# A change to a kernel

A Trainium2 kernel in Tile. Each change is traced through the code before it is run; then its result is given, and at the end why.

## The inputs

From the reference program:

~~~python
D_MODEL = 1024
BATCH = 1
SEQ = 2048
DEPTH = 1
DEC_BATCH = 8
DEC_SEQ = 16
PAST_LEN = 256
CHUNK = 64
N_PREV_CHUNKS = 8
ATT_PAST = N_PREV_CHUNKS * CHUNK
BAND = ATT_PAST + CHUNK
D_MIX = D_MODEL
D_ATT = D_MIX // 2
ATT_HEADS = 8
ATT_HEAD_DIM = D_ATT // ATT_HEADS
D_CONV = D_MIX - D_ATT
CONV_WIDTH = 31
REL_CLIP = 128
N_MEM = 256
MEM_HEADS = 4
MEM_HEAD_DIM = D_MODEL // MEM_HEADS
D_FF = -(-8 * D_MODEL // (3 * 256)) * 256
D_IN = 3 * D_ATT + 2 * D_CONV
EPS = 1e-6
NEG_INF = -1e30
kernel_name = "hybrid_streaming_encoder_step"
_drawn_inputs = setup_inputs
def setup_inputs(seed: int = 0) -> dict:
    key = jax.random.key(seed)
    ks = iter(jax.random.split(key, 40))
    f32 = jnp.float32
    nrm = lambda shape, s: jax.random.normal(next(ks), shape, f32) * s
    gain = lambda shape: 1.0 + nrm(shape, 0.02)
    R = min(ATT_PAST, PAST_LEN)
    return {
        "x_prompt": nrm((BATCH, SEQ, D_MODEL), 1.0),
        "x_sample": nrm((DEC_BATCH, DEC_SEQ, D_MODEL), 1.0),
        "cache_att_k": nrm((DEPTH, DEC_BATCH, R, ATT_HEADS, ATT_HEAD_DIM), 1.0),
        "cache_att_v": nrm((DEPTH, DEC_BATCH, R, ATT_HEADS, ATT_HEAD_DIM), 1.0),
        "cache_conv": nrm((DEPTH, DEC_BATCH, CONV_WIDTH - 1, D_CONV), 0.5),
        "cache_mem_k": nrm((DEPTH, DEC_BATCH, N_MEM, MEM_HEADS, MEM_HEAD_DIM), 1.0),
        "cache_mem_v": nrm((DEPTH, DEC_BATCH, N_MEM, MEM_HEADS, MEM_HEAD_DIM), 1.0),
        "mem_prompt": nrm((BATCH, N_MEM, D_MODEL), 1.0),
        "g_mix_pre": gain((DEPTH, D_MODEL)),
        "g_mix_post": gain((DEPTH, D_MODEL)),
        "w_in": nrm((DEPTH, D_MODEL, D_IN), D_MODEL ** -0.5),
        "rel_bias": nrm((DEPTH, ATT_HEADS, 2 * REL_CLIP + 1), 0.1),
        "conv_w": nrm((DEPTH, CONV_WIDTH, D_CONV), CONV_WIDTH ** -0.5),
        "conv_b": nrm((DEPTH, D_CONV), 0.01),
        "cln_g": gain((DEPTH, D_CONV)),
        "cln_b": nrm((DEPTH, D_CONV), 0.01),
        "w_out": nrm((DEPTH, D_MIX, D_MODEL), D_MIX ** -0.5),
        "g_mem_pre": gain((DEPTH, D_MODEL)),
        "g_mem_post": gain((DEPTH, D_MODEL)),
        "g_mem_kv": gain((DEPTH, D_MODEL)),
        "w_mq": nrm((DEPTH, D_MODEL, D_MODEL), D_MODEL ** -0.5),
        "w_mk": nrm((DEPTH, D_MODEL, D_MODEL), D_MODEL ** -0.5),
        "w_mv": nrm((DEPTH, D_MODEL, D_MODEL), D_MODEL ** -0.5),
        "w_mo": nrm((DEPTH, D_MODEL, D_MODEL), D_MODEL ** -0.5),
        "g_ffn_pre": gain((DEPTH, D_MODEL)),
        "g_ffn_post": gain((DEPTH, D_MODEL)),
        "w_gate": nrm((DEPTH, D_MODEL, D_FF), D_MODEL ** -0.5),
        "w_up": nrm((DEPTH, D_MODEL, D_FF), D_MODEL ** -0.5),
        "w_down": nrm((DEPTH, D_FF, D_MODEL), D_FF ** -0.5),
    }
def setup_inputs(seed=0):
    import zlib
    import numpy as np
    out = dict(_drawn_inputs(seed))
    spreads = {}
    factors = {'g_mix_pre': 2.788,
     'g_mix_post': 3.61,
     'rel_bias': 5.07,
     'conv_b': 3.786,
     'cln_g': 3.196,
     'cln_b': 6.872,
     'g_mem_pre': 4.542,
     'g_mem_post': 13.574,
     'g_mem_kv': 2.837,
     'g_ffn_pre': 11.198,
     'g_ffn_post': 22.425}
    for name, (base, spread) in spreads.items():
        noise = np.random.default_rng([zlib.crc32(name.encode()), seed]).standard_normal(out[name].shape)
        drawn = base * np.exp(spread * noise) if base else spread * noise
        out[name] = __import__('jax').numpy.asarray(drawn.astype(out[name].dtype))
    for name, factor in factors.items():
        out[name] = (out[name] * factor).astype(out[name].dtype)
    return out
~~~

## The kernel

This version passes the check below. Parts that the changes do not touch are left out, as marked.

~~~python
from contextlib import ExitStack
from itertools import islice
import concourse.bass as bass
import concourse.tile as tile
from concourse import mybir
from concourse.masks import make_identity
F32 = mybir.dt.float32
F32R = mybir.dt.float32r
BF16 = mybir.dt.bfloat16
AF = mybir.ActivationFunctionType
ALU = mybir.AluOpType
AX = mybir.AxisListType
PSUM = bass.MemoryType.PSUM
DRAM = bass.MemoryType.DRAM
P = 128
D = 1024
KC = D // P
NPT = 16
S_TILE = 16
H = 8
DH = 64
MH = 4
NM = 256
# ... lines 24 to 27 left out
DEC_S = 16
PAST = 256
EPS = 1e-6
NEG = -1e30
# ... lines 32 to 36 left out
SLAST = NPT * (H - 1) + 4
# ... lines 38 to 42 left out
GROUPS = [[[0, 1, 2], [3, 4, 5]], [[6, 7, 8], [9, 10, 11]], [[12, 13, 14], [15, S_TILE]]]
# ... lines 44 to 66 left out
class Region:
    def __init__(self):
        self.tags = {}
    def lay(self, arena, start, *entries):
        off = int(start * 256)
        for tag, kb, bufs in entries:
            step = -(-int(kb * 256) // 8) * 8
            self.tags[tag] = [[arena.find(off + i * step) for i in range(bufs)], step, 0]
            off += step * bufs
        return self
    def at(self, tag, kb, *places):
        self.tags[tag] = [[arena.find(int(o * 256)) for arena, offs in places for o in offs], int(kb * 256), 0]
        return self
    def tile(self, shape, dt, tag):
        entry = self.tags[tag]
        places, step, i = entry
        entry[2] = i + 1
        words = 1
        for d in shape[1:]:
            words *= d
        if dt == BF16:
            words //= 2
        assert words <= step, (tag, words, step)
        arena, off = places[i % len(places)]
        assert off + words <= arena.ap.shape[1], (tag, off, words)
        ap = arena.ap[:shape[0], off:off + words]
        if dt != arena.ap.dtype:
            ap = ap.bitcast(dt)
        if len(shape) > 2:
            names = "abcde"[:len(shape) - 1]
            ap = ap.rearrange("p (%s) -> p %s" % (" ".join(names), " ".join(names)),
                              **{c: d for c, d in zip(names[1:], shape[2:])})
        return ap
# ... lines 100 to 106 left out
class Build:
# ... lines 108 to 128 left out
    def early(self, ctx):
        phases = self.phases
        inner = ctx.enter_context(ExitStack())
        fa, fb = self.fa, self.fb = self.flex(ctx, (8192, F32)), self.flex(inner, (4096, F32))
        sbF, sbR, ps = self.sbF, self.sbR, self.ps
        self.w = Region().lay(sbF, 0, ("wf", 4, 3)).lay(sbR, 72, ("wh", 4, 4), ("wl", 4, 4))
# ... lines 135 to 151 stand in the diff
            self.phase_proj()
        if "att" not in phases:
            return
        self.kept = Region().lay(sbF, 0, ("attT", 32, 1), ("sums", 0.5, 1), ("attS", 2, 1))
        self.attT = self.t(self.kept, [P, 4, NPT * P], F32, "attT")
        self.sums = self.t(self.kept, [P, NPT, H], F32, "sums")
# ... lines 158 to 162 left out
    def nm(self, s):
        self.n += 1
        return f"{s}_{self.n}"
# ... lines 166 to 171 left out
    def t(self, pool, shape, dt, tag, bufs=None):
        if isinstance(pool, Region):
            return pool.tile(shape, dt, tag)
        kw = {} if bufs is None else {"bufs": bufs}
        return pool.tile(shape, dt, tag=tag, name=self.nm(tag), **kw)
# ... lines 177 to 180 left out
    def setup(self):
# ... lines 182 to 185 left out
        sb, ps = enter("sb"), enter("ps", space=PSUM)
        self.sbF = Arena(sb.tile([P, 13120], F32, tag="f", name="sbf"))
        sbr = Arena(sb.tile([P, 22528], F32R, tag="r", name="sbr"))
        self.xctx = ExitStack()
        sx = self.xctx.enter_context(self.tc.tile_pool(name=self.nm("sx"), bufs=1))
        self.sbR = Joined(sbr, Arena(sx.tile([P, 5120], F32R, tag="x", name="sbx")))
        self.ps = Arena(ps.tile([P, 4096], F32, tag="p", name="psb"))
# ... lines 193 to 198 left out
        self.qs = [self.dram(f"qs{i}", [2, P, NPT * P]) for i in range(4)]
        self.ks = [self.dram(f"ks{i}", [2, P, NPT * P]) for i in range(4)]
        self.vs = [self.dram(f"vs{i}", [P, 4, NPT, P]) for i in range(2)]
        self.cs = [self.dram(f"cs{i}", [P, 4 * P]) for i in range(NPT + 1)]
        self.x1 = [self.dram(f"x1_{i}", [P, D]) for i in range(NPT + 1)]
        self.x2 = [self.dram(f"x2_{i}", [P, D]) for i in range(NPT + 1)]
# ... lines 205 to 207 left out
    def bias_tables(self, pool):
        nc, A = self.nc, self.A
        fb = self.t(pool, [H, 768], F32, "fb")
        rv = self.t(pool, [H, 256], F32, "rv")
        nc.sync.dma_start(rv[:, :], A["rel_rev"])
        nc.vector.memset(fb[:, :511], 0.0)
        nc.vector.tensor_scalar(fb[:, :511], fb[:, :511], rv[:, 0:1], None, ALU.add)
        nc.vector.tensor_copy(fb[:, 511:767], rv[:, :])
        fd = self.t(self.dpool, [H, 768], F32, "fd")
        nc.sync.dma_start(fd[:, :767], fb[:, :767])
        yield
        toep = self.t(self.dpool, [H, P, 5 * P], F32, "toep")
        f0 = fd[0, :]
        nc.gpsimd.dma_start(toep[:, :, :], bass.AP(f0.tensor, f0.offset + 127, [[768, H], [-1, P], [1, 5 * P]]))
        self.toep = [toep[h] for h in range(H)]
    def rows(self, name, t):
        A = self.A
# ... lines 225 to 227 left out
    def wload(self, src, hi=None, lo=None):
# ... lines 229 to 239 left out
        nc.tensor.matmul(ps, lh, rh, start=start, stop=False, **kw)
        nc.tensor.matmul(ps, lh, rl, start=False, stop=False, **kw)
        nc.tensor.matmul(ps, ll, rh, start=False, stop=stop, **kw)
    def mm3h(self, y, lh, ll, rh, rl, start, stop):
        nc = self.nc
        for x, (l, r) in enumerate(((lh, rh), (lh, rl), (ll, rh))):
# ... lines 246 to 268 left out
        ps = self.t(pspool, [P, KC, P], F32, tag)
# ... lines 270 to 273 left out
    def prenorm_halves(self, pool, pspool, xt, gbc, hi, lo):
# ... lines 275 to 277 left out
        for k0 in range(0, KC, 4):
# ... lines 279 to 281 left out
            sl = slice(k0, k0 + 4)
            nc.scalar.copy(hi[:, sl, :], ps[:, :, :])
            nc.vector.tensor_tensor(lo[:, sl, :], ps[:, :, :], hi[:, sl, :].bitcast(F32), ALU.subtract)
    def postnorm(self, pool, y, xt, gbc, dst, dma=None, bufs=2):
# ... lines 286 to 290 left out
        nc.gpsimd.dma_start(dst, o[:, :])
    def finish(self, pool, y, xt, gbc, dst, parts, engine):
        nc = self.nc
        cols = [slice(x * D // parts, (x + 1) * D // parts) for x in range(parts)]
# ... lines 295 to 297 left out
        for x, c in enumerate(cols):
            nc.scalar.activation(junk[:, c], y[:, c], AF.Square, accum_out=ss[:, x:x + 1])
            engine.tensor_tensor(yg[:, c], y[:, c], gbc[:, c], ALU.mult)
# ... lines 301 to 303 left out
        for c in cols:
            nc.vector.scalar_tensor_tensor(xt[:, c], yg[:, c], r[:, :], xt[:, c], ALU.mult, ALU.add)
            nc.sync.dma_start(dst[:, c], xt[:, c])
# ... lines 307 to 310 left out
    def phase_mem(self):
        nc, A = self.nc, self.A
        fa, fb = self.fa, self.fb
        pool = (Region().lay(self.sbF, 26, ("xt", 4, 2), ("gbc", 4, 1), ("yf", 1, 3), ("fb", 3, 1), ("rv", 1, 1))
                .lay(self.sbF, 24, ("junk", 2, 1)).lay(fb, 0, ("f1o", 8, 2))
                .lay(fa, 0, ("f2o", 8, 2), ("ot", 4, 2), ("ss", 0.03125, 6), ("rstd", 0.03125, 6))
                .lay(self.sbR, 24, ("mh", 8, 1), ("ml", 8, 1), ("yh", 8, 2), ("yl", 8, 2)))
# ... lines 318 to 331 left out
        for which, wn, on in ((0, "w_mk", "new_mem_k_prompt"), (1, "w_mv", "new_mem_v_prompt")):
# ... lines 333 to 335 left out
            ot = [self.t(pool, [P, D], F32, "ot", 2) for _ in range(2)]
# ... lines 337 to 343 left out
            for j in range(KC):
                wh, wl = self.wload(A[wn][j])
                ps = self.t(ps_mm, [P, 512], F32, "mm")
                for k in range(KC):
                    c = slice(k * P, (k + 1) * P)
# ... lines 349 to 360 left out
            if which == 0:
                for h in range(MH):
                    ws = [self.wload(A["w_mqT"][2 * h + c]) for c in range(2)]
                    fo = self.t(pool, [P, KC, NM], F32, "f1o", 2)
                    for ic in range(KC):
                        ps = self.t(ps_mm, [P, 512], F32, "mm")
                        cc = slice(ic * P, (ic + 1) * P)
# ... lines 368 to 373 left out
            else:
                for h in range(MH):
                    ws = [self.wload(A["w_mo"][2 * h + c]) for c in range(2)]
                    fo = self.t(pool, [P, 2, D], F32, "f2o", 2)
                    for kb in range(2):
                        for o in range(2):
                            ps = self.t(ps_mm, [P, 512], F32, "mm")
                            oc = slice(o * 512, (o + 1) * 512)
                            kk = slice(kb * P, (kb + 1) * P)
# ... lines 383 to 387 left out
        for _ in tables:
            pass
    def phase_proj(self):
        nc, A = self.nc, self.A
# ... lines 392 to 398 stand in the diff
        cvec = self.t(pool, [P, 3, 4], F32, "cvec", 1)
        nc.sync.dma_start(cvec[:, 0, :], A["conv_b"])
        nc.sync.dma_start(cvec[:, 1, :], A["cln_g"])
        nc.sync.dma_start(cvec[:, 2, :], A["cln_b"])
        nc.vector.tensor_scalar(cwt[:, :, :], cwt[:, :, :], 0.5, None, ALU.mult)
        half = self.t(pool, [P, 2, 4], F32, "half", 1)
        nc.vector.tensor_scalar(half[:, :, :], cvec[:, 1:3, :], 0.5, None, ALU.mult)
        us = self.t(pool, [P, 4, DEC_B, HALO + DEC_S], F32, "us")
        def conv_halo():
            for i in range(2):
                cc = self.t(pool, [P, D], F32, "xt", 2)
                nc.sync.dma_start(cc[:120, :512], A["cache_conv"][i * 120:(i + 1) * 120, :])
                pt = self.t(ps_tr, [P, 4, P], F32, "tr")
                for j in range(4):
                    nc.tensor.transpose(pt[:, j, :120], cc[:120, j * P:(j + 1) * P], self.ident[:120, :120])
                for j in range(4):
# ... lines 415 to 422 stand in the diff
                nc.sync.dma_start(xt[:, :], self.rows("x", t))
                self.prenorm_halves(pool, ps_tr, xt, gbc, hh[:, :, i * P:(i + 1) * P], hl[:, :, i * P:(i + 1) * P])
            return hh, hl, len(sub) * P, sum(1 for t in sub if t != S_TILE) * P
        def project(blk, hsub):
            hh, hl, n, _ = hsub
            wh, wl = blk
            ps = self.t(ps_mm, [P, 512], F32, "mm")
            for k in range(KC):
                c = slice(k * P, (k + 1) * P)
                self.mm3(ps[:, :n], wh[:, c], wl[:, c], hh[:, k, :n], hl[:, k, :n], k == 0, k == KC - 1)
            return ps
        self.nsub = 0
# ... lines 435 to 446 left out
        def tick():
            for x, q in enumerate((vq, pq)):
# ... lines 449 to 459 left out
        def conv_pool(o, src, j, shape):
            nc.scalar.activation(o, src(0), AF.Identity, scale=cwt[:, j, 0:1], bias=cvec[:, 0, j:j + 1])
            for w in range(1, CW):
                yield
                tmp = self.t(pool, [P, 6 * P], F32, "ctmp", 2)
# ... lines 465 to 467 left out
        def conv_norm(t, cts, off):
# ... lines 469 to 484 left out
            for j in range(4):
                nc.scalar.activation(z[:, j, :], pz[:, j, :], AF.Identity, scale=half[:, 0, j:j + 1],
                                     bias=half[:, 1, j:j + 1])
# ... lines 488 to 499 left out
        def pairs(tiles, cts, first=0):
            norms = [conv_norm(t, cts, (first + x) * P) for x, t in enumerate(tiles)]
# ... lines 502 to 506 left out
        for gi, subs in enumerate(GROUPS):
            last = gi == len(GROUPS) - 1
            tiles = [t for s in subs for t in s]
            npr = sum(1 for t in tiles if t != S_TILE)
# ... lines 511 to 516 stand in the diff
                ut = self.t(pool, [P, HALO + 6 * P], F32, "ut", 6)
                if gi == 0:
                    nc.gpsimd.memset(ut[:, :HALO], 0.0)
                else:
                    nc.gpsimd.tensor_copy(ut[:, :HALO], prev_u[0][j][:, prev_u[1]:prev_u[1] + HALO])
# ... lines 522 to 525 left out
                for hsub in hs:
                    _, _, n, npc = hsub
# ... lines 528 to 533 left out
                    nc.vector.scalar_tensor_tensor(ut[:, HALO + off:HALO + off + npc], sg[:, :npc], 1.0, pv[:, :npc],
                                                   ALU.add, ALU.mult)
                    if npc < n:
                        nc.vector.scalar_tensor_tensor(us[:, j, :, HALO:],
                                                       sg[:, npc:n].rearrange("p (s w) -> p s w", w=DEC_S), 1.0,
                                                       pv[:, npc:n].rearrange("p (s w) -> p s w", w=DEC_S),
                                                       ALU.add, ALU.mult)
                    off += npc
# ... lines 542 to 544 left out
                if j < 3 or last:
# ... lines 546 to 550 left out
                if npr < len(tiles):
# ... lines 552 to 555 left out
            x_ = "x" if last else ""
            if last:
                vq += pairs(tiles[:-1], cts)
            for cg in range(2):
                wv = [self.wload(A["w_v"][cg, kh]) for kh in range(2)]
                for hsub, sub in zip(hs, subs):
                    hh, hl, _, _ = hsub
                    for i, t in enumerate(sub):
                        ps = self.t(ps_mm, [P, 512], F32, "mm")
                        tc_ = slice(i * P, (i + 1) * P)
                        for k in range(KC):
                            wh, wl = wv[k // 4]
                            c = slice((k % 4) * 256, (k % 4 + 1) * 256)
                            self.mm3(ps[:, :256], hh[:, k, tc_], hl[:, k, tc_], wh[:, c], wl[:, c], k == 0, k == KC - 1)
                        tick()
                        if t >= 12:
                            vo = self.t(pool, [P, 256], F32, "vo")
                            nc.scalar.copy(vo[:, :], ps[:, :256])
                            if t == S_TILE:
                                nc.sync.dma_start(self.vsamp[:, cg * 256:(cg + 1) * 256], vo[:, :])
                                nc.sync.dma_start(
                                    A["new_att_v_sample"][:, PAST - DEC_S:, cg * 256:(cg + 1) * 256], vo[:, :])
                            else:
                                nc.sync.dma_start(
                                    A["new_att_v_prompt"][(t - 12) * P:(t - 11) * P, cg * 256:(cg + 1) * 256], vo[:, :])
                        if t != S_TILE:
                            vv = self.t(pool, [P, 4, P], F32R, "vv", 2)
                            src = ps[:, :256].rearrange("p (h d) -> p h d", d=DH)
                            nc.scalar.copy(vv[:, :, :DH], src)
                            nc.vector.tensor_tensor(vv[:, :, DH:], src, vv[:, :, :DH].bitcast(F32), ALU.subtract)
                            nc.sync.dma_start(self.vs[cg][:, :, t, :], vv[:, :, :].bitcast(F32))
            if not last:
                nxt = [norm_sub(GROUPS[gi + 1][0])]
            if last:
# ... lines 590 to 596 left out
                for j in range(4):
                    uc = self.t(pool, [P, P], F32, "kx" + x_, 2)
# ... lines 599 to 602 left out
                nc.sync.dma_start(A["new_conv_sample"][:, HALO - DEC_S:, :],
                                  un[:, :, :].rearrange("p a b -> p (a b)"))
            def qk(which, j, blk, x):
                hsub, sub = hs[x], subs[x]
                dst = self.qs[j] if which == 0 else self.ks[j]
# ... lines 608 to 615 stand in the diff
                    nc.vector.scalar_tensor_tensor(sl[:, :npc], ps[:, :npc], 0.125,
                                                   sh[:, :npc].bitcast(F32), ALU.mult, ALU.subtract)
                    if npc < n:
                        nc.scalar.activation(self.qsamp[:, j, :], ps[:, npc:n], AF.Copy, scale=0.125)
                else:
                    nc.scalar.copy(sh[:, :npc], ps[:, :npc])
                    nc.vector.tensor_tensor(sl[:, :npc], ps[:, :npc], sh[:, :npc].bitcast(F32), ALU.subtract)
                    if npc < n:
                        nc.scalar.copy(self.ksamp[:, j, :], ps[:, npc:n])
                    for i, t in enumerate(sub):
                        if t < 12:
                            continue
                        kx = self.t(pool, [P, P], F32, "kx" + x_, 2)
                        nc.scalar.copy(kx[:, :], ps[:, i * P:(i + 1) * P])
                        pt = self.t(ps_tr, [P, 4, P], F32, "tr")
                        nc.tensor.transpose(pt[:, 0, :], kx[:, :], self.ident[:, :])
                        if j == 0:
                            kos[t] = self.t(pool, [P, 512], F32, "ko")
                        nc.scalar.copy(kos[t][:, j * P:(j + 1) * P], pt[:, 0, :])
                        if j < 3:
                            continue
                        if t == S_TILE:
# ... lines 638 to 650 stand in the diff
                    qk(w, 3, blks[w], x)
                if x == 0 and not last:
                    nxt.append(norm_sub(GROUPS[gi + 1][1]))
            if not last:
                vq += pq
                pq.clear()
                vq += pairs(tiles, cts)
            while pq:
                pump(pq, 1)
            if last:
                vq += pairs(tiles[-1:], cts, len(tiles) - 1)
        while vq:
# ... lines 663 to 682 stand in the diff
            nc.vector.tensor_tensor_reduce(out=z[:, :w], in0=ps, in1=bias, scale=-1.0, scalar=3e38,
                                           op0=ALU.add, op1=ALU.min, accum_out=nmx[:, :])
            nc.scalar.activation(z[:, :w], z[:, :w], AF.Exp, bias=nmx[:, :], scale=-1.0, accum_out=sm)
            return z
        def sample(s):
            kc = self.t(pool, [P, 2, 512], F32, "kc", 2)
            nc.sync.dma_start(kc[:, :, :], A["cache_att_k"][s].rearrange("(b p) d -> p b d", p=P))
            vc = self.t(pool, [P, 2, 512], F32, "vc", 2)
            nc.sync.dma_start(vc[:, :, :], A["cache_att_v"][s].rearrange("(b p) d -> p b d", p=P))
            vn = self.t(pool, [DEC_S, 512], F32, "vn", 2)
            nc.sync.dma_start(vn[:, :], self.vsamp[s * DEC_S:(s + 1) * DEC_S, :])
            yield
            kt = self.t(pool, [P, 4, PAST + DEC_S], F32, "kt", 1)
            for c2 in range(0, 4, 2):
                pt = self.t(ps_t, [P, 2, 2, P], F32, "t")
                for c in range(2):
                    for b in range(2):
                        cc = slice((c2 + c) * P, (c2 + c + 1) * P)
                        nc.tensor.transpose(pt[:, c, b, :], kc[:, b, cc], self.ident[:, :])
                nc.scalar.copy(kt[:, c2:c2 + 2, :PAST].rearrange("p c (b k) -> p c b k", k=P), pt[:, :, :, :])
                yield
            nc.gpsimd.tensor_copy(kt[:, :, PAST:], self.ksamp[:, :, s * DEC_S:(s + 1) * DEC_S])
            yield
            qb = qbds[s % 2]
            for o in range(2):
                rr = slice(o * DH, (o + 1) * DH)
                nc.vector.tensor_copy(qb[rr, :, o * DEC_S:(o + 1) * DEC_S],
                                      self.qsamp[rr, :, s * DEC_S:(s + 1) * DEC_S])
# ... lines 711 to 713 left out
            for c in range(4):
                nc.tensor.matmul(ps, qb[:, c * P:(c + 1) * P], kt[:, c, :], start=c == 0, stop=c == 3)
            sm = self.t(pool, [P, 1], F32, "sm", 2)
            z = softmax_band(ps, n, bs[:, :], sm[:, :])
            nc.vector.reciprocal(sm[:, :], sm[:, :])
            nc.gpsimd.tensor_scalar(z[:, :n], z[:, :n], sm[:, :], None, ALU.mult)
# ... lines 720 to 724 left out
            pp = self.t(pool, [P, 3, P], F32, "pp", 1)
            nc.scalar.copy(pp[:, :2, :], pt[:, :2, :])
            nc.scalar.copy(pp[:DEC_S, 2, :], pt[:DEC_S, 2, :])
            yield
            po = self.t(ps_o, [P, 4, 32], F32, "o")
            for c in range(4):
                cc, hc = slice(c * P, (c + 1) * P), slice(c * 32, (c + 1) * 32)
                for b in range(2):
                    nc.tensor.matmul(po[:, c, :], vc[:, b, cc], pp[:, b, hc], start=b == 0, stop=False)
                nc.tensor.matmul(po[:, c, :], vn[:, cc], pp[:DEC_S, 2, hc], start=False, stop=True)
# ... lines 735 to 756 stand in the diff
            nb = t - j0 + 1
            n = nb * P
            tq = slice(t * P, (t + 1) * P)
            ps = self.t(ps_s, [P, 8, P], F32, "s")
            a = 1 if nb == 5 else 0
            for lo, hi in ([(1, 4), (4, 6)] if nb == 5 else [(0, nb)]):
                kk = slice((j0 + lo - a) * P, (j0 + hi - a) * P)
                for x, kx in enumerate((k2, kl)):
                    nc.tensor.matmul(ps[:, lo:hi, :], q2[:, tq], kx[:, kk], start=x == 0, stop=x == 1)
            return softmax_band(ps[:, a:a + nb, :].rearrange("p a b -> p (a b)"), n, bt[:, W5 - n:], sm)
        def transp(zs, t, quad):
            if t % 4 == 0:
                quad = [self.t(pool, [P, 20, P], F32R, f"p{c}{t // 4 % 2}") for c in "hl"]
# ... lines 770 to 784 left out
        def values(h, hd, t, quad):
            v2 = hd[3]
# ... lines 787 to 789 left out
            for x, (src, j) in enumerate(ops):
                a, b = max(0, j - t), min(4, j + 5 - t)
                off = a * W5 + (j - t - a + 4) * P
                nc.tensor.matmul(po[:, a:b, :], v2[:, j, :],
                                 bass.AP(src.tensor, src.offset + off, [src.ap[0], [W5 - P, b - a], [1, P]]),
                                 start=x == 0, stop=x == len(ops) - 1, skip_group_check=True)
            tmp = self.t(pool, [DH, 4 * P], F32, "otmp", 2)
            nc.scalar.copy(tmp[:, :], po[DH:].rearrange("p a b -> p (a b)"))
            rr = slice((h % 2) * DH, (h % 2 + 1) * DH)
# ... lines 799 to 805 stand in the diff
        qbds = []
        for _ in range(2):
            qb = self.t(pool, [P, 4, P + 2 * DEC_S], F32, "qbd")
            nc.gpsimd.memset(qb[:, :, :], 0.0)
            qbds.append(qb)
# ... lines 811 to 814 left out
        LT = 4
        LV = 6
        for i in range(n + LV + 1):
            if i < n:
                h, t = units[i]
# ... lines 820 to 826 stand in the diff
                h, t = units[u]
                quads[u // 4] = transp({x: zq.get((h, x)) for x in range(t - t % 4, t + 1)}, t, quads.get(u // 4))
            u = i - LV
            if 0 <= u < n and u % 4 == 3:
                h, t = units[u]
                values(h, heads[h], t - 3, quads.pop(u // 4))
            if i % NPT and (i % 2 == 0 or i > SLAST):
                next(fill, None)
            if i == n - NPT:
                self.selectors()
            if i in WEIGH:
                for _ in self.weigh(WEIGH.index(i), ps_t, "t"):
                    pass
            if i in (n - 13, n - 11, n - 9, n - 7):
                next(self.wo_load)
# ... lines 842 to 848 stand in the diff
        nc.vector.tensor_copy(expand[:, :, :, :].rearrange("p a b d -> p (a b) d"),
                              eye[:, :].unsqueeze(2).to_broadcast([2 * H, H, DH]))
        self.expand = expand[:, :, :, :].rearrange("p a b d -> p a (b d)")
        self.rts = {}
    def weigh(self, t, ps, tag):
# ... lines 854 to 856 left out
        rs = self.t(pool, [P, 2, H], F32R, "rs", 2)
        nc.vector.tensor_copy(rs[:, 0, :], rc[:, :])
        nc.vector.tensor_tensor(rs[:, 1, :], rc[:, :], rs[:, 0, :].bitcast(F32), ALU.subtract)
        yield
        pt = self.t(ps, [P, 512], F32, tag)
        nc.tensor.transpose(pt[:2 * H, :P], rs[:, :, :].bitcast(F32).rearrange("p a h -> p (a h)"),
                            self.ident[:, :])
        self.rts[t] = self.t(pool, [2 * H, P], F32R, "rt")
        nc.scalar.copy(self.rts[t][:, :], pt[:2 * H, :P])
    def out_weights(self):
# ... lines 867 to 873 stand in the diff
            self.w, self.lo_engine = pool, nc.gpsimd if engine == "P" else nc.vector
            self.wo.append(self.wload(self.A["w_out"][k], hi, lo))
            if k == 3:
                pool.at("wf", 4, (self.sbF, [34.5, 38.5, 42.5]))
            yield
    def mixout(self, ctx):
        nc, A = self.nc, self.A
        sbF, sbR = self.sbF, self.sbR
        fr, ff = self.flex(ctx, (4096, F32R)), self.fa
        pool = (Region().lay(sbF, 34.5, ("wf", 4, 3), ("gbc", 4, 1))
                .at("ct", 2, (ff, [2, 10])).lay(ff, 0, ("an", 2, 1)).lay(ff, 5, ("po", 4, 1))
                .lay(ff, 12, ("junk", 2, 1), ("xt", 4, 2), ("sh", 4, 1), ("ss", 0.03125, 6), ("rstd", 0.03125, 6),
                     ("nmx", 0.03125, 1), ("sm", 0.03125, 1), ("ri", 0.03125, 1)).lay(ff, 28, ("sgain", 4, 1))
# ... lines 887 to 893 stand in the diff
        ws, self.w = self.wo, pool
        gbc = self.gain(pool, "g_mix_post", "gbc")
        def prep(t):
            ct = self.t(pool, [P, 4, P], F32, "ct", 2)
            nc.sync.dma_start(ct[:, :, :].rearrange("p a b -> p (a b)"), self.cs[t])
            if t == S_TILE:
                att = self.attS[:, :, :]
            else:
                rt = self.rts.pop(t)
                pt = self.t(ps_p, [P, 512], F32, "p")
                for j in range(4):
                    nc.tensor.matmul(pt[:, j * P:(j + 1) * P], self.expand[:, j, :], rt[:, :], start=True, stop=True)
# ... lines 906 to 911 left out
            for sl, src in ((slice(4, 8), ct[:, :, :]), (slice(0, 4), att)):
                nc.scalar.copy(mh[:, sl, :], src)
                nc.vector.tensor_tensor(ml[:, sl, :], src, mh[:, sl, :].bitcast(F32), ALU.subtract)
# ... lines 915 to 921 left out
        order = [S_TILE] + list(range(NPT))
# ... lines 923 to 927 left out
        for i, t in enumerate(order):
# ... lines 929 to 932 left out
            y = [self.t(ps_y, [P, 512], F32, "y")[:, :] for _ in range(2)]
# ... lines 934 to 941 left out
            for _ in pre:
# ... lines 943 to 946 left out
            cols = [slice(o * 512, (o + 1) * 512) for o in range(2)]
# ... lines 948 to 957 left out
        for _ in fill:
            pass
    def cross_sample(self, pool, ps_so, ps_p):
# ... lines 961 to 965 left out
        h = self.t(pool, [P, D], F32, "sh", 1)
# ... lines 967 to 971 left out
        def split(src):
            hi = self.t(pool, [P, D], F32R, "kvh")
            lo = self.t(pool, [P, D], F32R, "kvl")
# ... lines 975 to 981 left out
        def transposed(src, dst, scale=1.0):
            th = self.t(pool, [P, KC, P], F32R, "sTh", 1)
            tl = self.t(pool, [P, KC, P], F32R, "sTl", 1)
            for half in range(2):
                sl = slice(4 * half, 4 * half + 4)
                pt = self.t(ps_p, [P, 4, P], F32, "p")
                for k in range(4):
                    nc.tensor.transpose(pt[:, k, :], src(4 * half + k), self.ident[:, :])
                nc.scalar.activation(th[:, sl, :], pt[:, :, :], AF.Copy, scale=scale)
                nc.vector.scalar_tensor_tensor(tl[:, sl, :], pt[:, :, :], scale, th[:, sl, :].bitcast(F32),
                                               ALU.mult, ALU.subtract)
                yield
            dst += [th, tl]
# ... lines 995 to 1001 left out
        def places(s):
            own = s * DEC_S
            other = (own + 64) % P
            return [slice(o, o + DEC_S) for o in (own, other)]
# ... lines 1006 to 1008 left out
        def pad(s, T):
            if s >= 2:
                blank(s - 2)
            for c, src in zip(places(s), T):
# ... lines 1013 to 1017 left out
        def gather(dst, src, g):
            own, other = slice(g * 64, g * 64 + 64), slice(64 - g * 64, P - g * 64)
            nc.scalar.copy(dst[own], src[other])
            nc.vector.tensor_tensor(dst[own], dst[own], src[own], ALU.add)
        col = lambda x: lambda k: x[:, k * P:(k + 1) * P]
# ... lines 1023 to 1035 left out
        def keys(s, half):
# ... lines 1037 to 1039 left out
            kl = self.t(pool, [P, 4, NM], F32R, "kvl")
            for b in range(2):
                bs = slice(b * P, (b + 1) * P)
# ... lines 1043 to 1052 left out
        for x, (s, half) in enumerate(jobs):
            kh, kl = next(ahead)
# ... lines 1055 to 1069 left out
        nmx = self.t(pool, [P, MH], F32, "nmx", 1)
        nc.vector.tensor_reduce(nmx[:, :], z[:, :, :], axis=AX.X, op=ALU.max, negate=True)
        sm = self.t(pool, [P, MH], F32, "sm", 1)
# ... lines 1073 to 1111 left out
    def phase_cross(self, ctx):
        nc, A = self.nc, self.A
        sbF, sbR = self.sbF, self.sbR
        fr = Joined(*self.flex(ctx, *[(1024, F32R)] * 11))
# ... lines 1116 to 1129 left out
        def load(src, tag, engine=nc.vector):
# ... lines 1131 to 1137 left out
        def norm(t):
            xt = self.t(pool, [P, D], F32, "xt", 4)
            nc.sync.dma_start(xt[:, :], self.x1[t])
            hh = self.t(pool, [P, KC, P], F32R, "sh", 3)
            hl = self.t(pool, [P, KC, P], F32R, "sl", 3)
            self.prenorm(pool, ps_t, xt, gpre, hh[:, :, :], hl[:, :, :], tag="t", keep=True)
            return xt, hh, hl
        def scores(hh, hl, where="s"):
# ... lines 1146 to 1149 left out
            nmx = self.t(pool, [P, MH], F32, "nmx", 2)
            nc.vector.tensor_reduce(nmx[:, :], sv, axis=AX.X, op=ALU.max, negate=True)
            z = self.t(pool, [P, MH, NM], F32, "z", 2)
            sm = self.t(pool, [P, MH], F32, "sm", 2)
# ... lines 1154 to 1178 left out
        def natural(g, p):
# ... lines 1180 to 1183 left out
            dst = self.hn[g]
# ... lines 1185 to 1215 left out
        for t in range(NPT):
            pp = probs(z) if t < NPT - 1 else self.last_probs
# ... lines 1218 to 1231 left out
    def shift_caches(self, name, s):
        keep = PAST - DEC_S
        src = self.A["cache_att_" + name][s, DEC_S:, :]
        dst = self.A[f"new_att_{name}_sample"][s, :keep, :]
        order = [[512, keep], [PAST * 512, 2], [1, 512]]
        self.nc.sync.dma_start(bass.AP(dst.tensor, dst.offset, order), bass.AP(src.tensor, src.offset, order))
    def gate_up(self, ctx):
        nc, A = self.nc, self.A
        sbF, sbR = self.sbF, self.sbR
# ... lines 1241 to 1296 left out
        for g in range(3):
            n = sum(p[2] for p in PAIRS[g])
            for fp in range(NF // 2):
# ... lines 1300 to 1303 left out
                for x in range(2):
# ... lines 1305 to 1334 left out
                    dst = af[:, 0 if x == 0 else 2, :n]
# ... lines 1336 to 1343 left out
                    dst = af[:, 3 if x == 0 else 5, :n]
# ... lines 1345 to 1371 left out
    def down(self, ctx):
        nc, A = self.nc, self.A
        sbF, sbR = self.sbF, self.sbR
# ... lines 1375 to 1517 left out
def kernel(**inputs):
# ... lines 1519 to 1522 left out
    for name, a in layout(inputs).items():
        arrays[f"in_{name}_dram"] = a
        A[name] = nc.dram_tensor(f"in_{name}_dram", a.shape, mybir.dt.from_np(a.dtype), kind="ExternalInput").ap()
    for i, (name, shape, _) in enumerate(_OUTS):
        A[name] = nc.dram_tensor(f"out_{i}_dram", shape, F32, kind="ExternalOutput").ap()
# ... lines 1528 to 1531 left out
~~~

## The check

Each version is built for the chip and then run in the instruction-level simulator with its race detector on. The run must end, and the outputs must be finite and agree with the reference within bounds. A version can fail by a data race, a semaphore race, a deadlock, NaN or inf, wrong values, a read of memory that it has not written, or a refusal by the build. The simulator fills memory that was never written with NaN and refuses most reads of bytes that still belong to an earlier tile. Tile gives a tile its slot at its first write; tiles of one tag take their slots in the order in which the code first writes them, while other ready work may be reordered; a deadlock over slots is found when the kernel is built.

## Change 1, to the kernel above

~~~diff
--- before.py
+++ after.py
@@ -135,17 +135,19 @@
         self.psa = Region().lay(ps, 0, ("mm", 2, 4), ("tr", 4, 2))
         self.ap = (Region()
                    .lay(sbF, 12, ("gbc", 4, 1), ("xt", 4, 2), ("junk", 2, 1), ("ut", 3.1171875, 6))
-                   .lay(sbF, 12, ("qhx", 1.5, 2), ("qlx", 1.5, 2), ("kxx", 0.5, 2), ("vo", 1, 3), ("ko", 2, 5))
+                   .lay(sbF, 12, ("qkx", 3, 2), ("kxx", 0.5, 2), ("vo", 1, 3), ("ko", 2, 5))
                 .lay(sbF, 44.75, ("us", 5.75, 1), ("cwt", 0.484375, 1), ("cvec", 0.0625, 1), ("half", 0.0625, 1))
                    .lay(fb, 0, ("ct", 3, 5), ("bst", 0.03125, 2), ("bmv", 0.03125, 2), ("ss", 0.03125, 6),
                         ("rstd", 0.03125, 6))
                    .lay(fa, 0, ("xn", 2, 2), ("z", 2, 2), ("th", 2, 1), ("sg", 1.5, 2),
-                        ("ctmp", 3, 2), ("qh", 1.5, 2), ("ql", 1.5, 2), ("kx", 0.5, 2))
+                        ("ctmp", 3, 2), ("qk", 3, 2), ("kx", 0.5, 2))
                    .lay(sbR, 0, *[(f"h{c}{i}", 12, 1) for i in range(3) for c in "hl"])
+                   .lay(sbR, 56, ("hhz", 8, 1), ("hlz", 8, 1))
                    .lay(sbR, 104, ("vv", 2, 2)))
         smp = Region().lay(fa, 28, ("qsamp", 2, 1), ("ksamp", 2, 1))
         self.qsamp = self.t(smp, [P, 4, P], F32, "qsamp")
         self.ksamp = self.t(smp, [P, 4, P], F32, "ksamp")
+        self.att_pools()
         if "mem" in phases:
             self.phase_mem()
         if "proj" in phases:
@@ -392,7 +394,6 @@
         pool = self.ap
         ps_mm = ps_tr = Region().lay(self.ps, 0, ("mm", 2, 4), ("tr", 2, 2), ("ca", 4, 1))
         self.lo_engine = nc.gpsimd
-        big = [P, KC, 3 * P]
         gbc = self.gain(pool, "g_mix_pre", "gbc")
         cwt = self.t(pool, [P, 4, CW], F32, "cwt", 1)
         nc.sync.dma_start(cwt[:, :, :], A["conv_w"])
@@ -415,8 +416,8 @@
                     nc.scalar.activation(us[:, j, 4 * i:4 * i + 4, :HALO],
                                          pt[:, j, :120].rearrange("p (s w) -> p s w", w=HALO), AF.Copy, scale=2.0)
         def norm_sub(sub):
-            hh = self.t(pool, big, F32R, f"hh{self.nsub % 3}", 1)
-            hl = self.t(pool, big, F32R, f"hl{self.nsub % 3}", 1)
+            x = self.nsub % 3 if len(sub) == 3 else "z"
+            hh, hl = [self.t(pool, [P, KC, len(sub) * P], F32R, f"h{c}{x}", 1) for c in "hl"]
             self.nsub += 1
             for i, t in enumerate(sub):
                 xt = self.t(pool, [P, D], F32, "xt", 2)
@@ -511,6 +512,9 @@
             L = npr * P
             t0 = tiles[0]
             hs = nxt
+            if last:
+                first = self.head_tiles(0)
+                self.head_load(0, first, 0, t0)
             uts = []
             cts = []
             for j in range(4):
@@ -608,8 +612,8 @@
                 _, _, n, npc = hsub
                 ps = project(blk, hsub)
                 tick()
-                sh = self.t(pool, [P, 3 * P], F32R, "qh" + x_, 2)
-                sl = self.t(pool, [P, 3 * P], F32R, "ql" + x_, 2)
+                sp = self.t(pool, [P, 2, 3 * P], F32R, "qk" + x_, 2)
+                sh, sl = sp[:, 0, :], sp[:, 1, :]
                 col = t0 * P + (hs[0][3] if x else 0)
                 if which == 0:
                     nc.scalar.activation(sh[:, :npc], ps[:, :npc], AF.Copy, scale=0.125)
@@ -638,13 +642,16 @@
                             nc.sync.dma_start(A["new_att_k_sample"][:, PAST - DEC_S:, :], kos[t][:, :])
                         else:
                             nc.sync.dma_start(A["new_att_k_prompt"][(t - 12) * P:(t - 11) * P, :], kos[t][:, :])
-                nc.sync.dma_start(dst[0, :, col:col + npc], sh[:, :npc].bitcast(F32))
-                nc.sync.dma_start(dst[1, :, col:col + npc], sl[:, :npc].bitcast(F32))
+                nc.sync.dma_start(dst[:, :, col:col + npc].rearrange("c p n -> p c n"),
+                                  sp[:, :, :npc].bitcast(F32))
             for j in range(3):
                 for which in (1, 0):
                     blk = self.wload(A["w_in"][which * 4 + j])
                     for x in range(2):
                         qk(which, j, blk, x)
+                if last and j == 0:
+                    self.head_load(0, first, t0, NPT)
+                    self.head0 = first
             blks = {w: self.wload(A["w_in"][w * 4 + 3]) for w in (1, 0)}
             for x in range(2):
                 for w in (1, 0):
@@ -663,20 +670,41 @@
             pump(vq, 1)
         nc.sync.dma_start(A["new_conv_sample"][:, :HALO - DEC_S, :],
                           A["cache_conv"].rearrange("(s w) d -> s w d", w=HALO)[:, DEC_S:, :])
+    def att_pools(self):
+        sbF, sbR, fa, fb = self.sbF, self.sbR, self.fa, self.fb
+        self.attp = (Region().lay(sbF, 34.5, ("kc", 4, 2), ("kt", 4.25, 1), ("pp", 1.5, 1), ("vn", 2, 1))
+                     .at("z", 2.5, (fa, [24]), (fb, [0, 2.5, 5]), (fa, [10, 12.5, 15, 17.5]))
+                     .lay(fb, 7.5, ("vc", 4, 2), ("nmx", 0.03125, 12), ("sm", 0.03125, 2))
+                     .lay(fa, 0, ("qbd", 2.5, 2), ("otmp", 2, 1), ("bs", 1.0625, 1)).lay(fa, 19, ("bt", 2.5, 2))
+                     .lay(sbR, 0, ("q20", 8, 1), ("k20", 8, 1), ("kl0", 8, 1), ("q21", 8, 1), ("k21", 8, 1), ("kl1", 8, 1),
+                          ("v20", 8, 1), ("ph1", 10, 1), ("pl1", 10, 1), ("v21", 8, 1))
+                     .lay(sbR, 88, ("ph0", 10, 1), ("pl0", 10, 1)))
+    def head_tiles(self, h):
+        nc, pool, odd = self.nc, self.attp, h % 2
+        row = [P, NPT * P]
+        q2, k2, kl = [self.t(pool, row, F32R, f"{n}{odd}", 1) for n in ("q2", "k2", "kl")]
+        v2 = self.t(pool, [P, NPT, P], F32R, f"v2{odd}", 1)
+        bt = self.t(pool, [P, 5 * P], F32, "bt", 2)
+        nc.sync.dma_start(bt[:, :], self.toep[h][:, :])
+        nc.gpsimd.memset(bt[:DH, 5 * P - DH:], NEG)
+        nc.gpsimd.memset(bt[DH:, :DH], NEG)
+        return q2, k2, kl, v2, bt
+    def head_load(self, h, tiles, a, b):
+        nc = self.nc
+        q2, k2, kl, v2, _ = tiles
+        c = slice(a * P, b * P)
+        rr = slice(h % 2 * DH, (h % 2 + 1) * DH)
+        for o in range(2):
+            half = slice(o * DH, (o + 1) * DH)
+            for dst, src in ((k2, self.ks[h // 2][0]), (q2, self.qs[h // 2][o]), (kl, self.ks[h // 2][1])):
+                nc.sync.dma_start(dst[half, c].bitcast(F32), src[rr, c])
+        nc.sync.dma_start(v2[:, a:b, :].bitcast(F32), self.vs[h // 4][:, h % 4, a:b, :])
     def attention(self):
         nc, A = self.nc, self.A
-        sbF, sbR, ps, fa, fb = self.sbF, self.sbR, self.ps, self.fa, self.fb
-        pool = (Region().lay(sbF, 34.5, ("kc", 4, 2), ("kt", 4.25, 1), ("pp", 1.5, 1), ("vn", 2, 1))
-                .at("z", 2.5, (fa, [15, 17.5, 20, 22.5, 25]), (fb, [0, 2.5, 5]))
-                .lay(fb, 7.5, ("vc", 4, 2), ("nmx", 0.03125, 12), ("sm", 0.03125, 2))
-                .lay(fa, 0, ("qbd", 2.5, 2), ("otmp", 2, 1), ("bs", 1.0625, 1)).lay(fa, 10, ("bt", 2.5, 2))
-                .at("q20", 8, (sbR, [0])).at("k20", 8, (sbR, [8])).at("kl0", 8, (sbR, [16])).at("v20", 8, (sbR, [72]))
-                .at("q21", 8, (sbR, [24])).at("k21", 8, (sbR, [32])).at("kl1", 8, (sbR, [40])).at("v21", 8, (sbR, [80]))
-                .lay(sbR, 48, ("ph0", 10, 1), ("pl0", 10, 1)).lay(sbR, 88, ("ph1", 10, 1), ("pl1", 10, 1)))
+        ps, pool = self.ps, self.attp
         ps_s = ps_t = ps_o = Region().lay(ps, 0, ("s", 4, 2), ("t", 2, 3), ("o", 2, 1))
         W5 = 5 * P
         toep = self.toep
-        row = [P, NPT * P]
         def softmax_band(ps, w, bias, sm):
             z = self.t(pool, [P, W5], F32, "z", 6)
             nmx = self.t(pool, [P, 1], F32, "nmx", 12)
@@ -735,22 +763,6 @@
             ss = slice(s * DEC_S, (s + 1) * DEC_S)
             nc.vector.tensor_copy(self.attS[:DH, :, ss], po[:DH, :, :DEC_S])
             nc.vector.tensor_copy(self.attS[DH:, :, ss], po[DH:, :, DEC_S:])
-        def load_head(h):
-            jj, odd = h // 2, h % 2
-            rr = slice(odd * DH, (odd + 1) * DH)
-            q2 = self.t(pool, row, F32R, f"q2{odd}", 1)
-            k2 = self.t(pool, row, F32R, f"k2{odd}", 1)
-            kl = self.t(pool, row, F32R, f"kl{odd}", 1)
-            v2 = self.t(pool, [P, NPT, P], F32R, f"v2{odd}", 1)
-            nc.gpsimd.dma_start(q2[:, :], self.qs[jj][:, rr, :])
-            for c, dst in ((0, k2), (1, kl)):
-                nc.gpsimd.dma_start(dst[:, :], self.ks[jj][c, rr, :].unsqueeze(0).to_broadcast([2, DH, NPT * P]))
-            nc.gpsimd.dma_start(v2[:, :, :], self.vs[h // 4][:, h % 4, :, :])
-            bt = self.t(pool, [P, W5], F32, "bt", 2)
-            nc.sync.dma_start(bt[:, :], toep[h][:, :])
-            nc.gpsimd.memset(bt[:DH, W5 - DH:], NEG)
-            nc.gpsimd.memset(bt[DH:, :DH], NEG)
-            return q2, k2, kl, v2, bt
         def scores(hd, t, sm):
             q2, k2, kl, v2, bt = hd
             j0 = max(0, t - 4)
@@ -799,7 +811,7 @@
             nc.vector.tensor_tensor(self.attT[rr, h // 2, t * P:(t + 4) * P], po[:DH].rearrange("p a b -> p (a b)"),
                                     tmp[:, :], ALU.add)
         units = [(h, t) for h in range(H) for t in range(NPT)]
-        heads = {0: load_head(0)}
+        heads = {0: self.head0}
         bs = self.t(pool, [P, PAST + DEC_S], F32, "bs")
         for h in range(H):
             nc.sync.dma_start(bs[h * DEC_S:(h + 1) * DEC_S, :], toep[h][:DEC_S, PAST:2 * PAST + DEC_S])
@@ -820,7 +832,8 @@
                 if t == 0:
                     fill = sample(h)
                 if t == 6 and h + 1 < H:
-                    heads[h + 1] = load_head(h + 1)
+                    heads[h + 1] = self.head_tiles(h + 1)
+                    self.head_load(h + 1, heads[h + 1], 0, NPT)
                 zq[h, t] = scores(heads[h], t, self.sums[:, t, h:h + 1])
             u = i - LT
             if 0 <= u < n:
@@ -842,7 +855,7 @@
     def selectors(self):
         nc = self.nc
         pool = self.wp = Region().lay(self.fa, 27.5, ("eye", 0.03125, 1), ("rc", 0.03125, 2)).lay(
-            self.sbR, 68, ("expand", 2, 1), ("rt", 0.5, 3), ("rs", 0.0625, 2))
+            self.sbR, 84, ("expand", 2, 1), ("rt", 0.5, 3), ("rs", 0.0625, 2))
         eye = self.t(pool, [2 * H, H], F32, "eye")
         nc.vector.tensor_tensor(eye[:, :], self.ident[:2 * H, :H], self.ident[:2 * H, H:2 * H], ALU.add)
         expand = self.t(pool, [2 * H, 4, 2, DH], F32R, "expand")
@@ -867,7 +880,7 @@
         nc = self.nc
         pool = Region().at("wf", 4, (self.sbF, [34.5]), (self.fb, [7.5]))
         self.wo = []
-        for k, (o, engine) in enumerate(zip((0, 8, 16, 72, 24, 32, 48, 56), "PPPPVPVP")):
+        for k, (o, engine) in enumerate(zip((0, 8, 16, 48, 24, 32, 72, 56), "PPPPVPVP")):
             pool.lay(self.sbR, o, (f"woh{k}", 4, 1), (f"wol{k}", 4, 1))
             hi = self.t(pool, [P, D], F32R, f"woh{k}")
             lo = self.t(pool, [P, D], F32R, f"wol{k}")
@@ -887,7 +900,7 @@
                 .lay(fr, 0, ("pad0", 4, 1), ("pad1", 4, 1))
                 .at("mh", 4, (sbR, [40, 88])).at("ml", 4, (sbR, [44, 92]))
                 .lay(sbR, 96, ("sTh", 4, 1), ("sTl", 4, 1))
-                .at("kvh", 4, (sbR, [64, 80]), (fr, [8])).at("kvl", 4, (sbR, [104, 84]), (fr, [12])))
+                .at("kvh", 4, (sbR, [64, 80]), (fr, [8])).at("kvl", 4, (sbR, [68, 104]), (fr, [12])))
         ps_y = ps_p = ps_so = Region().lay(self.ps, 0, ("y", 2, 3), ("p", 2, 3), ("so", 4, 1))
         for _ in self.wo_load:
             pass
~~~

### Trace

1. Hunks in order.
- `early`: `qhx`/`qlx` become `qkx` (3 KB, 2 slots); `qh`/`ql` become `qk`; new `hhz`/`hlz` at sbR 56; `att_pools()` runs early.
- `phase_proj`: `big` is gone; `norm_sub` picks `h{c}{0..2}` or `z`; the last group calls `head_tiles`/`head_load`.
- `qk`: one pair tile `sp` and one DMA over both planes.
- `att_pools`: new map of `z`, `bt`, `q2*`, `k2*`, `kl*`, `v2*`, `p*`.
- `head_tiles`/`head_load` replace `load_head`, with sync DMAs in place of gpsimd ones.
- `selectors` moves to sbR 84; weights 3 and 6 swap 72 and 48; `kvl` goes to [68, 104].

2. Staging tags. `qkx` covers sbF 12 to 18 and `kxx` 18 to 19, as `qhx`+`qlx` did. `qk` covers fa 19 to 25 and `kx` 25 to 26, because 4+4+2+3+6 puts it at 19. A tile `[P, 2, 3 * P]` is 768 words, equal to 3 KB. The spans are unchanged.

3. Does `z` of `norm_sub` hit live halves? The subs by `nsub` are 0:[0,1,2] in slot 0, 1:[3,4,5] in slot 1, 2:[6,7,8] in slot 2, 3:[9,10,11] in slot 0, 4:[12,13,14] in slot 1, 5:[15,16] in `z`. `hhz` is 8*256 = 2048 words = 8 KB at 56 to 64, and `hlz` is at 64 to 72. They overlap slot 2 (48 to 72), owned by sub 2. Sub 5 is normalised under `if x == 0 and not last:` in group 1, after both `qk(w, 3, blks[w], x)` with x = 0, which are the last readers of sub 2. Program order has the readers first and Tile orders the overlap. `hh[:, k, :n]` has n = 256, which fits.

4. Early head 0 tiles: `q20` 0–8, `k20` 8–16, `kl0` 16–24, `v20` 48–56. In the last group the live halves are slot 1 (24–48) and 56–72, with weights at 72–104. Slot 0 (sub 3) had its last reader at the end of group 1, before `self.head_load(0, first, 0, t0)`. No collision there.

5. Is the DRAM data written before those loads? The first call covers tiles 0 to 11, whose `qs[0]`, `ks[0]` and `vs[0]` were issued in groups 0 and 1. The second, `head_load(0, first, t0, NPT)`, comes after j = 0, which has written columns 1536 to 2047 of `ks[0]` and `qs[0]` for both subs; `vs[0]` tiles 12 to 15 come from the earlier `cg` loop. `self.toep` is set while `phase_mem` drains its tables. Every source precedes its reader.

6. Are the contents right? For o = 0, 1, `q2[half]` takes `qs[0][o]` rows `rr`: high above low, as the old `self.qs[jj][:, rr, :]` gave. `k2` has plane 0 twice and `kl` plane 1 twice, matching the broadcast. The merged store `"c p n -> p c n"` pairs `sp[:, c, :]` with plane c. Both sides of each load are seen as F32, so no DMA cast on sync arises. Whether the builder objects to F32R bytes that arrive through a bitcast is not printed, and the Trainium skill does not say.

7. Attention's sbR map by sum: 0–48 for six rows, `v20` 48–56, `ph1` 56–66, `pl1` 66–76, `v21` 76–84; `ph0`/`pl0` 88–108. The joined halves meet at 88, so no tile straddles them. `selectors` takes 84 to 86, then 1.5, then 0.125, ending at 87.625. That fits under 88.

8. The fa map in attention: `qbd` 0–5, `otmp` 5–7, `bs` 7–8.0625, `bt` `.lay(fa, 19, ("bt", 2.5, 2))` at 19–21.5 and 21.5–24. `z` is at fa 24–26.5, fb 0, 2.5, 5, then fa 10, 12.5, 15, 17.5. Does the last place end before `bt`? 17.5 + 2.5 = 20, while `bt` slot 0 starts at 19. In words, `z` place 7 is 4480 to 5120 and `bt` slot 0 is 4864 to 5504. They share 256 words, which are `z` columns 384 to 639 and `bt` columns 0 to 255. The old map had `bt` 10–15 and `z` from 15, disjoint.

9. Is place 7 used wide while `bt` is live? `places[i % len(places)]` gives one place per `softmax_band`. Units i = 0 to 6 take places 0 to 6. The sample generator is advanced at i = 2, 4, 6 and then has passed only its loads and the two `kt` copies, so it has taken no `z`. Unit 7 (h = 0, t = 7) takes place 7: j0 = 3, nb = 5, n = 640. Its `tensor_tensor_reduce` and Exp write `z[:, :640]`, hence columns 0 to 255 of head 0's `bt`.

10. Who reads those columns next? Unit 8 passes `bt[:, W5 - n:]` with n = 640, so columns 0 to 639. The first 256 now hold unit 7's exponentials, between 0 and 1, in place of the far-past bias, and `memset(bt[DH:, :DH], NEG)` is overwritten too. Units 8 to 15 of head 0 use those overwritten columns. Heads 2, 4 and 6 also sit in slot 0 (`bt` alternates), each loaded once, and `z` returns to place 7 about every eight calls. Conversely, the `bt` load for a later even head can overwrite a `z` still wanted by `transp`.

11. What kind of failure? All these are views of one Tile tile per arena, so the overlapping accesses are ordered and every byte was written: no race, no unwritten read. The results stay finite. Keys outside the band get weight in 64 rows of a tile, and the far bias, of spread about 0.5 (0.1 × 5.07), is replaced by a number in 0 to 1. Attention of four of the eight heads is off by a large fraction.

12. Remaining places. `out_weights`: weight 3 at 48–56 is loaded at i ≥ n - 13, after weights 0 to 2; head 6's last `values` is at i = n - 11 and weight 3 comes at n - 7, program-ordered after it. Weight 6 is at 72–80 and weight 7 at 56–64, both issued after the loop. `kvh` 64–68 and 80–84, `kvl` 68–72 and 104–108 stay clear of weights, of `expand` at 84 and of `sTl` ending at 104. No second fault.

13. Weighing. The certain finding is the 1 KB overlap of `z` place 7 with even heads' `bt`, first met at unit 8 of head 0 on every schedule, since program order fixes write before read. The builder's view of the bitcast loads is only an open possibility. The forecast is finite but wrong outputs.

Verdict before the run: it gives wrong values (chance of passing: 5 in 100).

### Result

The version produced NaN or inf.

~~~text
NonfiniteError: dt.float32@psb_72_set+512:[[4096, 128], [1, 512]]_acted has 32768 nonfinite elements, 50%
~~~

## Trying a fix

Step 8's overlap, by step 10's converse: head 4's `bt` load puts -1e30 in unit (3, 4)'s `z` before `transp`. Tile 4's last 64 rows likely overflow Square: 32768 elements, 50%, at `y` slot 1, `psb_72_set+512`. Step 11's finiteness fails. `z` must end by fa 19.

~~~diff
--- before.py
+++ after.py
@@ -674,5 +674,5 @@
         sbF, sbR, fa, fb = self.sbF, self.sbR, self.fa, self.fb
         self.attp = (Region().lay(sbF, 34.5, ("kc", 4, 2), ("kt", 4.25, 1), ("pp", 1.5, 1), ("vn", 2, 1))
-                     .at("z", 2.5, (fa, [24]), (fb, [0, 2.5, 5]), (fa, [10, 12.5, 15, 17.5]))
+                     .at("z", 2.5, (fa, [24]), (fb, [0, 2.5, 5]), (fa, [9, 11.5, 14, 16.5]))
                      .lay(fb, 7.5, ("vc", 4, 2), ("nmx", 0.03125, 12), ("sm", 0.03125, 2))
                      .lay(fa, 0, ("qbd", 2.5, 2), ("otmp", 2, 1), ("bs", 1.0625, 1)).lay(fa, 19, ("bt", 2.5, 2))
~~~

The four places now cover fa 9 to 19: `bs` ends at 8.0625 and `bt` starts at 19, so eight separate `z` places remain and the early `bt` keeps its address. The new start at 9 meets only `th` of the projection, an earlier use that Tile orders. The NaN-or-inf stop may have hidden a fault in the early head loads or the moved weights, but the printed spans and orders there hold, so a pass is likely. Chance of passing: 90 in 100.

The patched version passed the check.

The pass confirms that separating `z` from `bt` ends the failure; the patched version was not run on a chip. It cures the fault and gives up nothing. That the overflow arises at mixout's `y` rests on left-out lines. "must end by fa 19" is too strong: `bt` at 20 and the first `z` at 25 also fit. "meets only `th`" is false: `f2o` slot 1, at 8 to 16, covers 9 too.

## Why change 1 failed

`Region` hands out offsets and checks neither one tag against another nor whether a tile is still wanted, so keeping tags that live together apart is the map's own task. Before the change `bt` ended at fa 15, where the fa places of `z` began. The rule is arithmetic of the code. A chip would run the same overwriting program, so it would be harmed too (not run).

The trace in hindsight. Step 8 found the overlap; step 11 went wrong: "The results stay finite". Step 10 had written that "the `bt` load for a later even head can overwrite a `z` still wanted by `transp`" and never counted a case. Only the other direction, exponentials landing on bias, was followed, and that one is finite.

The count needed printed lines: `if t == 6 and h + 1 < H:`, `LT = 4`, eight `z` places, and `sample(h)`, which calls `softmax_band` once per head. Numbered from 0, the `z` tiles not yet passed to `transp` at the `bt` load of i = 22 are 19 to 22, which miss place 7; at i = 54 they are 53 to 56, and 55 hits; at i = 86 number 87 is unit 82, a 384-column tile that the overlap does not reach. The -1e30 comes from `nc.gpsimd.memset(bt[DH:, :DH], NEG)` after the load's DMA, in the last 64 rows of columns 384 to 447 of unit (3, 4)'s `z`. The `AF.Square` in `finish` shows how such a finite entry can become inf.

Step 11's "four of the eight heads" is also short: head 3, an odd one, is damaged as well. Step 13's forecast of finite outputs rested on step 11 and is false with it.

To carry over. When a hand-laid map makes two tags overlap, follow the overwrite in both directions, counting which slot is live at each write. If a mask constant such as -1e30 can land in probabilities, carry it through the later products and squares before calling the result finite.
